# A change to a kernel

A Trainium2 kernel in Tile. Each change is traced through the code before it is run; then its result is given, and at the end why.

## The reference

~~~python
import numpy as np
def setup_inputs():
    batch, seq, dim = (32, 512, 2048)
    return {'x': np.random.randn(batch, seq, dim).astype(np.float32)}
def reference(x: np.ndarray) -> np.ndarray:
    half_dim = x.shape[-1] // 2
    x1, x2 = (x[..., :half_dim].copy(), x[..., half_dim:].copy())
    silu_x1 = x1 * (1 / (1 + np.exp(-x1)))
    return (silu_x1 * x2).astype(np.float32)
import numpy as _np_drawn
_drawn = setup_inputs
def setup_inputs():
    _np_drawn.random.seed(145520721)
    return _drawn()
~~~

## The kernel

This version passes the check below.

~~~python
from contextlib import ExitStack
import concourse.bass as bass
import concourse.tile as tile
from concourse import bass_utils, mybir
from concourse._compat import with_exitstack
@with_exitstack
def kernel_body(
    ctx: ExitStack,
    tc: tile.TileContext,
    x: bass.AP,
    out: bass.AP,
):
    nc = tc.nc
    P = nc.NUM_PARTITIONS
    x_flat = x.flatten_outer_dims()
    out_flat = out.flatten_outer_dims()
    num_rows, in_cols = x_flat.shape
    half = in_cols // 2
    dt = x_flat.dtype
    K = 8
    FIRST = [2] * (K // 2)
    LAST = [2, 3, 3]
    OPENING = [
        (slice(0, None, 4), slice(None)),
        (slice(2, None, 4), slice(None)),
        (slice(1, None, 2), slice(None)),
    ]
    RUN = 2
    n_tiles = num_rows // (P * K)
    pool = ctx.enter_context(tc.tile_pool(name="pool", bufs=1))
    xts = [pool.tile([P, K, in_cols], dt, name=f"xt{b}") for b in range(2)]
    ots = [pool.tile([P, K, half], dt, name=f"ot{b}") for b in range(2)]
    def view(flat, i):
        return flat.rearrange("(g p t k) d -> g t p k d", p=P, t=RUN, k=K)[i // RUN, i % RUN]
    ctx.enter_context(tc.manual_schedule(engines={mybir.EngineType.Activation, mybir.EngineType.DVE}))
    sent = []
    loads, stores, silus, muls = {}, {}, {}, {}
    def implied(later, earlier, reason):
        for x in later:
            for y in earlier:
                tc.declare_no_dep(x, y, reason=reason)
    def earlier(done, i):
        return [ins for j in range(i % 2, i, 2) for ins in done[j]]
    def after(later, first):
        tc.add_manual_dep(
            later,
            first.name,
            mybir.DependencyInfo(mybir.DependencyClass.NoSync, mybir.DependencyReason.DATA),
            reason="order in which the transfers take their semaphores",
        )
    def settle_all_but(n, others):
        rest = nc.sync.nop(nofuse=True)
        for ins in sent[:-n] + others:
            tc.add_manual_dep(
                rest.ins,
                ins.name,
                mybir.DependencyInfo(mybir.DependencyClass.Sync, mybir.DependencyReason.DATA),
                reason="sync sees each earlier transfer land before the last ones",
            )
    def move(queue, out, in_):
        ins = queue.dma_start(out=out, in_=in_).ins
        sent.append(ins)
        return ins
    def load(i):
        loads[i] = [move(nc.sync, xts[i % 2][:], view(x_flat, i))]
        if i >= 2:
            implied(loads[i], earlier(loads, i), "the multiplies that this load awaits came after those loads")
            implied(loads[i], earlier(silus, i), "the multiplies that this load awaits came after those activations")
    def parts(sizes):
        assert sum(sizes) == K
        return [slice(sum(sizes[:n]), sum(sizes[:n + 1])) for n in range(len(sizes))]
    def compute(i, ot, chunks):
        xt = xts[i % 2]
        silus[i], muls[i] = [], []
        for ks in chunks:
            silus[i].append(
                nc.scalar.activation(
                    out=xt[:, ks, :half],
                    in_=xt[:, ks, :half],
                    func=mybir.ActivationFunctionType.Silu,
                ).ins
            )
            muls[i].append(nc.vector.tensor_mul(out=ot[:, ks], in0=xt[:, ks, :half], in1=xt[:, ks, half:]).ins)
        implied(muls[i], loads[i], "each multiply awaits an activation that came after the load")
        if i >= 2:
            implied(silus[i], earlier(silus, i), "the load that this activation awaits came after those activations")
            implied(silus[i], earlier(muls, i), "the load that this activation awaits came after those multiplies")
            implied(muls[i], earlier(muls, i), "the store that this multiply awaits came after those multiplies")
    def store(i, ot, pieces):
        ov = view(out_flat, i)
        stores[i] = [move(nc.scalar, ov[ps, ks], ot[ps, ks]) for ps, ks in pieces]
    ALL = slice(None)
    load(0)
    load(1)
    for i in range(n_tiles):
        ot = ots[i % 2]
        last = i == n_tiles - 1
        compute(i, ot, parts(FIRST if i == 0 else LAST if last else [K]))
        pieces = [(ALL, ALL)]
        if i == 0:
            pieces = OPENING
        elif last:
            pieces = [(ALL, ks) for ks in parts(LAST)]
        load_first = i // 4 % 2
        if load_first and i + 2 < n_tiles:
            load(i + 2)
        store(i, ot, pieces)
        if load_first and i + 2 < n_tiles:
            after(stores[i][0], loads[i + 2][0])
        if not load_first and i + 2 < n_tiles:
            load(i + 2)
            after(loads[i + 2][0], stores[i][-1])
    settle_all_but(1, muls[n_tiles - 1])
_INS = ['x']
_OUTS = [((32, 512, 1024), 'float32')]
def kernel(**inputs):
    import numpy as _np
    import concourse.bacc as _bacc
    import concourse.tile as _tile
    from concourse import mybir as _mybir
    from concourse.bass_utils import run_bass_kernel_spmd as _run
    nc = _bacc.Bacc("TRN2", target_bir_lowering=False, num_devices=1)
    arrays, args = {}, []
    for name in _INS:
        a = _np.ascontiguousarray(inputs[name])
        if a.dtype.kind in "iu":
            a = a.astype(_np.int64)
        arrays[f"in_{name}_dram"] = a
        args.append(nc.dram_tensor(f"in_{name}_dram", a.shape, _mybir.dt.from_np(a.dtype), kind="ExternalInput").ap())
    for i, (shape, dtype) in enumerate(_OUTS):
        dt = _mybir.dt.from_np(_np.dtype(dtype))
        args.append(nc.dram_tensor(f"out_{i}_dram", shape, dt, kind="ExternalOutput").ap())
    with _tile.TileContext(nc) as tc:
        kernel_body(tc, *args)
    r = _run(nc, [arrays], core_ids=[0])
    got = tuple(r.results[0][f"out_{i}_dram"] for i in range(len(_OUTS)))
    return got[0]
~~~

## The check

Each version is built for the chip and then run in the instruction-level simulator with its race detector on. The run must end, and the outputs must be finite and agree with the reference within bounds. A version can fail by a data race, a semaphore race, a deadlock, NaN or inf, wrong values, a read of memory that it has not written, or a refusal by the build. The simulator fills memory that was never written with NaN and refuses most reads of bytes that still belong to an earlier tile. Tile gives a tile its slot at its first write; tiles of one tag take their slots in the order in which the code first writes them, while other ready work may be reordered; a deadlock over slots is found when the kernel is built.

## Change 1, to the kernel above

~~~diff
--- before.py
+++ after.py
@@ -20,11 +20,6 @@
     K = 8
     FIRST = [2] * (K // 2)
     LAST = [2, 3, 3]
-    OPENING = [
-        (slice(0, None, 4), slice(None)),
-        (slice(2, None, 4), slice(None)),
-        (slice(1, None, 2), slice(None)),
-    ]
     RUN = 2
     n_tiles = num_rows // (P * K)
     pool = ctx.enter_context(tc.tile_pool(name="pool", bufs=1))
@@ -62,7 +57,12 @@
         sent.append(ins)
         return ins
     def load(i):
-        loads[i] = [move(nc.sync, xts[i % 2][:], view(x_flat, i))]
+        xt, xv = xts[i % 2], view(x_flat, i)
+        if i == 1:
+            few = slice(0, K - 1)
+            loads[i] = [move(nc.sync, xt[:, few], xv[:, few])] + lead
+            return
+        loads[i] = [move(nc.sync, xt[:], xv)]
         if i >= 2:
             implied(loads[i], earlier(loads, i), "the multiplies that this load awaits came after those loads")
             implied(loads[i], earlier(silus, i), "the multiplies that this load awaits came after those activations")
@@ -90,6 +90,10 @@
         ov = view(out_flat, i)
         stores[i] = [move(nc.scalar, ov[ps, ks], ot[ps, ks]) for ps, ks in pieces]
     ALL = slice(None)
+    lead = [
+        move(nc.scalar, xts[1][:, K - 1, cols], view(x_flat, 1)[:, K - 1, cols])
+        for cols in (slice(0, half), slice(half, in_cols))
+    ]
     load(0)
     load(1)
     for i in range(n_tiles):
@@ -97,9 +101,7 @@
         last = i == n_tiles - 1
         compute(i, ot, parts(FIRST if i == 0 else LAST if last else [K]))
         pieces = [(ALL, ALL)]
-        if i == 0:
-            pieces = OPENING
-        elif last:
+        if last:
             pieces = [(ALL, ks) for ks in parts(LAST)]
         load_first = i // 4 % 2
         if load_first and i + 2 < n_tiles:
~~~

### Trace

**Step 1. The diff in order.**
- Hunk 1 deletes `OPENING`, the three partition slices used to store tile 0.
- Hunk 2 rewrites `load(i)`. For i == 1 the sync transfer covers only `few = slice(0, K - 1)`, rows 0 to 6 of `xts[1]`, and `loads[1]` becomes that transfer plus `lead`.
- Hunk 3 adds `lead`: two transfers on `nc.scalar` into `xts[1][:, 7, 0:1024]` and `xts[1][:, 7, 1024:2048]`, placed before `load(0)`.
- Hunk 4 stores tile 0 with one transfer, `(ALL, ALL)`, in place of three.

No pool tag, tile shape or PSUM bank changes.

**Step 2. Shapes and coverage.** 32 * 512 = 16384 rows and P * K = 1024, so `n_tiles` = 16. `xts[1]` is [128, 8, 2048] fp32. The main transfer writes rows 0..6, all 2048 columns. The first lead (call it A) writes row 7, columns 0..1023. The second (B) writes row 7, columns 1024..2047. The DRAM side applies the same indices to `view(x_flat, 1)`, which is [128, 8, 2048]. The union is the whole tile with nothing written twice. Both sides of each lead are [128, 1024] with a contiguous last dim of the same dtype, and the scalar queue may issue a plain copy. All bytes get a writer, and the right data.

**Step 3. Names.** `load(1)` reads `lead` as a closure variable. `lead` is assigned before `load(0)` and `load(1)` are called, and needs only `move`, `xts`, `view`, `half` and `in_cols`, all defined by then. `OPENING` has no remaining use. That place holds.

**Step 4. Does the transfer count shift the semaphore rotation?** Before: load0, load1, three stores of tile 0, then load2 as the sixth transfer (index 5). After: A 0, B 1, load0 2, load1 3, store0 4, load2 5. From load2 onward each transfer keeps its index, and the total stays 16 + 20 = 36 against 18 + 18 = 36. With eight hardware DMA clocks, index 5 and later take the same places if they are dealt in rotation; the dealing itself is not printed. If places were dealt in the order of the code, the first reuse of B's place would be index 9, load4. The sequence there is 5 load2, 6 store1, 7 load3, 8 store2, 9 load4. Nothing before index 8 meets a place already used.

**Step 5. Tile 0, first trip.** `compute(0)` uses chunks of two rows on `xts[0]`. Each activation reads rows that load0 writes; its wait on load0 is kept. Each multiply reads both halves of its rows, and its edge to load0 is declared away, but load0 is one transfer covering both halves. When the activation has waited for its full completion, the second half has landed too. The single store reads all of `ots[0]` and so depends on all four multiplies. `after(loads[2][0], stores[0][-1])` names that one store, so the list index is valid. Tile 0 closes.

**Step 6. Tile 1: who waits for A?** `compute(1, ...)` has one chunk, `slice(0, 8)`. The activation is

`in_=xt[:, ks, :half]`, `out=xt[:, ks, :half]`

It touches rows 0..7, columns 0..1023. It overlaps the main transfer in rows 0..6 and A in row 7. No `implied` call removes these edges at i = 1, because the silu declarations sit under `if i >= 2`. So the activation waits for both. The multiply waits for the activation, hence for A and the main transfer.

**Step 7. Tile 1: who waits for B?** The multiply reads `in1=xt[:, ks, half:]`, which includes row 7, columns 1024..2047, B's bytes. The natural edge is multiply to B. But the line

`implied(muls[i], loads[i], "each multiply awaits an activation that came after the load")`

runs with `loads[1]` = [main, A, B], so `tc.declare_no_dep` is called for multiply 1 and B. The stated reason needs the activation to await B. Does it? In elements of a partition, the activation's last access is 7 * 2048 + 1023 = 15359, and B begins at 7 * 2048 + 1024 = 15360. They share no element; even the range spanning the activation's whole pattern stops one element short of B. No data edge joins activation 1 to B.

**Step 8. Can another path supply the order?**
- Queue order: B is issued on the scalar queue before activation 1. The Trainium skill's page "DMA: Bandwidth & Descriptors" says completion is not FIFO per issuing engine and that only the full semaphore increment means the data landed. Issue order on ACT therefore gives nothing.
- A's completion: B is a separate transfer with its own increment. The same page states that two DMAs through one engine are not ordered in their writes, so A landing does not show that B landed.
- The main transfer writes rows 0..6, disjoint from B, so it does not wait for B.
- DVE's earlier waits: multiplies of tile 0 wait on silu 0, which waits on load0. None names B.
- `ots[1]` is first written by multiply 1, so no store wait is brought in.
- Semaphore reuse: index 9 comes after multiply 1 in the program, so any wait tied to reuse of B's place arrives too late.
- `settle_all_but(1, ...)` includes B in `sent[:-1]`, but only as a sync wait at the end of the kernel.

Nothing orders B's write before multiply 1's read of the same SBUF bytes.

**Step 9. What values appear?** B carries 128 * 4096 bytes = 512 KiB and is issued at the very start, while multiply 1 follows 8 MiB of load0, nearly 7 MiB of load1, and several activations. In simulated time B will most likely have landed, so NaN from unwritten bytes is unlikely and numbers probably agree. The missing order remains for the race detector.

**Step 10. Later trips.** At i = 3, `load(3)` waits on multiply 1, and `earlier(loads, 3)` returns main, A and B, so the write-after-write edge to B is declared away as well. Multiply 1 never waited for B, so load3 overwriting row 7 is also unordered with B. A middle trip such as i = 8 uses one full load, whose activation waits for all of it, as does the last, i = 15, with `LAST` chunks summing to 8. These close by the argument of step 5. A later wait on a semaphore shared with B might also be doubtful, but that comes after multiply 1.

**Step 11. Weighing.** Build, space, coverage and tile 0 hold. The fault met first is the read of `xts[1][:, 7, 1024:2048]` by multiply 1 with no wait for lead B, its edge having been removed on a reason that is true only for A and the main transfer. It is present on every schedule. The semaphore doubt and the unordered overwrite by load3 rank behind it. The forecast is a data race report on SBUF. The remaining chance of a pass rests on unseen builder behaviour, such as dependencies tracked over the whole tile, which would make activation 1 wait for B.

Verdict before the run: it fails with a data race (chance of passing: 7 in 100).

### Result

The version failed with a data race.

~~~text
RaceCondition: Single-core race (core 0)
READ(xt1_59) without proper synchronization with prior op WRITE(xt1_59) that updates DMAHW2_49 to 16, but this READ only waited on DMAHW2_49 >= 0. The prior op is SDMA packets on HWDGE queue of Activation (qActDynamicHW) engines 0,1,2,3,4,5,6,7,8,9,10,11,12,13,14,15 (#1 on engine 0).
Prior Instruction I-65 : ACT DMACopy out=[dt.float32@xt1_59_set+15360:[[16384, 128], [1, 1024]]] in=[dt.float32@in_x_dram_set+31744:[[32768, 128], [1, 1024]]] queue=qActDynamicHW mode=Copy oob_is_err=True cce_op=AluOpType.bypass single_packet=False ant_dge_precooked=True  update:S[DMAHW2_49]+=16
Current Instruction I-79 : DVE TensorTensor wait:S[Activation_49]>=5 out=[dt.float32@ot1_61_set:[[8192, 128], [1, 8192]]] in=[dt.float32@xt1_59_set:[[16384, 128], [2048, 8], [1, 1024]], dt.float32@xt1_59_set+1024:[[16384, 128], [2048, 8], [1, 1024]]] op=AluOpType.mult  update:S[DVE_49]++1
~~~

## Trying a fix

Step 7 found it. I-65 is the second lead, at offset 15360 = 7 * 2048 + 1024, raising DMAHW2_49 to 16. I-79 is multiply 1, waiting only for Activation_49 >= 5. The repair keeps that lead out of the declaration against `loads[i]`.

~~~diff
--- before.py
+++ after.py
@@ -82,5 +82,5 @@
             )
             muls[i].append(nc.vector.tensor_mul(out=ot[:, ks], in0=xt[:, ks, :half], in1=xt[:, ks, half:]).ins)
-        implied(muls[i], loads[i], "each multiply awaits an activation that came after the load")
+        implied(muls[i], loads[i][:2], "each multiply awaits an activation that came after the load")
         if i >= 2:
             implied(silus[i], earlier(silus, i), "the load that this activation awaits came after those activations")
~~~

`loads[1]` holds main, first lead, second lead, so the slice keeps the edge from multiply 1 to the second lead; other lists have one entry. Load 3 awaits multiply 1, which makes its declared-away edge to that lead true. The new wait for 16 is safe if the semaphore's next user follows multiply 1, as store 2 and load 4 do through multiply 2. A small risk remains in the unseen dealing of semaphores. Chance of passing: 92 in 100.

The patched version passed the check.

The pass bears out the cause: with the second lead kept out of the declaration, the race is gone. The patched version was not run on a chip. The patch cures the fault and adds no order beyond the read's own need; multiply 1 gives up only its freedom to start before that lead lands. The slice `[:2]` relies on the order of `loads[1]`. No other printed place needs mending.

## Why change 1 failed

The rule that decides the case comes from the Trainium skill's page "DMA: Bandwidth & Descriptors": completion is not FIFO per issuing engine, and only the full increment means that the data landed.

Before the change one load filled both halves of tile 1, so the activation's wait covered the multiply too. By that page a chip is exposed as well: the multiply could read stale bytes, though the long loads before it make this unlikely (not run).

The trace in hindsight. The forecast before the run was right. Step 7 decided it, by testing the stated reason against B's columns; step 8 ruled out other orders.

Step 3 is false in "needs only `move`, `xts`, `view`, `half` and `in_cols`": `lead` also uses `nc`, `x_flat` and `K`, all defined earlier. Step 9 is false in "nearly 7 MiB of load1": 128 * 7 * 8192 bytes is exactly 7 MiB.

Step 4 rests on a guess of eight clocks dealt in rotation; the dealing is not printed. The result settles step 11's doubt about whole-tile tracking: activation 1 gave no order against B.

Step 10's second fault, load3 overwriting row 7 unordered with B, is absent from the patched version, where load3 awaits multiply 1 and that awaits B.

To carry over. When a load is split into several transfers under an existing `declare_no_dep`, check for each piece that the instruction meant to carry the order does wait for that piece, through an overlap with its bytes or through another kept wait; issue order on the queue does not replace the missing wait.
